# A change to a kernel

A Trainium2 kernel in raw Bass. Each change is traced through the code before it is run; then its result is given, and at the end why.

## The inputs

From the reference program:

~~~python
D_MODEL = 1024
BATCH = 1
SEQ = 256
DEPTH = 2
MEM_LEN = 256
EPS = 1e-6
Q_BLOCK = 128
A_HEADS = 8
A_QK_DIM = 64
A_V_DIM = 2 * A_QK_DIM
A_WIDTH = A_HEADS * A_V_DIM
B_WIDTH = D_MODEL // 2
CONV_W = 3
C_HEADS = 12
C_DIM = 128
C_WIDTH = C_HEADS * C_DIM
X_HEADS = 4
X_DIM = 128
X_WIDTH = X_HEADS * X_DIM
EVEN_MIX = A_WIDTH + B_WIDTH + X_WIDTH
ODD_MIX = C_WIDTH + X_WIDTH
EVEN_IN = 4 * A_WIDTH + 4 * B_WIDTH + 2 * X_WIDTH
ODD_IN = 4 * C_WIDTH + C_HEADS + 2 * X_WIDTH
DEPTH_2 = 1
GRID_W = 64
CTX_LEN = 256
HEAD_DIM = 64
ATTN_HEADS = 8
ATTN_KV_HEADS = 2
GQA_GROUP = ATTN_HEADS // ATTN_KV_HEADS
RET_HEADS = 8
ATTN_WIDTH = ATTN_HEADS * HEAD_DIM
KV_WIDTH = ATTN_KV_HEADS * HEAD_DIM
RET_WIDTH = RET_HEADS * HEAD_DIM
MIX_WIDTH = ATTN_WIDTH + RET_WIDTH
IN_PROJ_WIDTH = ATTN_WIDTH + 2 * KV_WIDTH + 4 * RET_WIDTH
FFN_HIDDEN = -(-8 * D_MODEL // (3 * 256)) * 256
N_MOD = 6
QBLOCK = 128
RET_CHUNK = 128
ROPE_BASE = 10000.0
ATTN_SCALE = HEAD_DIM ** -0.5
def setup_inputs(seed=0):
    out = dict(first_inputs(seed))
    for name, value in second_inputs(seed + 1).items():
        if name != "x":
            out[name + "_2"] = value
    return out
def setup_inputs(seed=0):
    import zlib
    import numpy as np
    out = dict(_drawn_inputs(seed))
    spreads = {}
    factors = {'e_norm_g': 3.112,
     'e_a_q_norm_g': 8.0,
     'e_a_k_norm_g': 8.0,
     'e_a_out_norm_g': 7.789,
     'e_b_conv_b': 8.0,
     'e_x_q_norm_g': 8.0,
     'e_x_k_norm_g': 8.0,
     'e_mem_norm_g': 8.0,
     'o_norm_g': 8.0,
     'o_c_q_norm_g': 8.0,
     'o_c_k_norm_g': 8.0,
     'o_x_q_norm_g': 8.0,
     'o_x_k_norm_g': 8.0,
     'o_mem_norm_g': 8.0,
     'g_post_mix_2': 200.0,
     'g_pre_ffn_2': 86.31,
     'g_post_ffn_2': 190.879,
     'q_norm_g_2': 64.0,
     'k_norm_g_2': 64.0,
     'ctx_2': 3.382,
     'c_ctx_2': 3.86,
     'b_mod_2': 8.0,
     'g_pre_mix_2': 8.0,
     'ret_decay_fwd_2': 8.0,
     'ret_decay_bwd_2': 8.0}
    for name, (base, spread) in spreads.items():
        noise = np.random.default_rng([zlib.crc32(name.encode()), seed]).standard_normal(out[name].shape)
        drawn = base * np.exp(spread * noise) if base else spread * noise
        out[name] = __import__('jax').numpy.asarray(drawn.astype(out[name].dtype))
    for name, factor in factors.items():
        out[name] = (out[name] * factor).astype(out[name].dtype)
    return out
~~~

## The kernel

This version passes the check below. Parts that the changes do not touch are left out, as marked.

~~~python
import math
from contextlib import ExitStack
import numpy as np
import concourse.bass as bass
from concourse import mybir
F32 = mybir.dt.float32
F32R = mybir.dt.float32r
ACT = mybir.ActivationFunctionType
ALU = mybir.AluOpType
AX = mybir.AxisListType
P = 128
D = 1024
T = 256
NT = T // P
KT = D // P
CW = 512
SUBK = 2
RAWK = 4
RAW_SLOTS, SPLIT_SLOTS, LEAD = 3, 4, 3
# ... lines 20 to 22 left out
EVEN_Y, ODD_Y, MIX_Y = 2048, 2048, 1024
BIG = -1e30
ROW = dict(e_norm=0, e_mem=8, o_norm=16, o_mem=24, pre_mix=32, pre_ffn=40, b_mod=48, c=96, c_ctx=104,
           conv_w=112, conv_b=124)
ROW2 = dict(aq=0, ak=1, aon=2, exq=3, exk=4, cq=5, ck=6, oxq=7, oxk=8)
CONST = {}
# ... lines 29 to 31 left out
    parts = {
        "ident": np.eye(P, dtype=np.float32),
        "tri": (p <= t).astype(np.float32),
        "dist": np.concatenate([np.where(p >= t[:, :P], p - t[:, :P], 1e34),
                                np.where(p + P >= t, p + P - t, 1e34)], axis=1).astype(np.float32),
    }
    pos = np.arange(T).reshape(NT, P).T.astype(np.float32)
    parts["expo"] = np.concatenate([pos + 1, T - pos, T - 1 - pos, pos], axis=1)
    at, out = 0, []
# ... lines 41 to 44 left out
    first = np.concatenate(out, axis=1)
    j = np.arange(T).reshape(NT, P).T[:, :, None]
    i = np.arange(T)[None, None, :]
    ret = np.concatenate([np.maximum(i - j, 0).reshape(P, -1), np.maximum(j - i, 0).reshape(P, -1),
                          (0.125 * (1 + (i == j))).reshape(P, -1)], axis=1).astype(np.float32)
    tok = np.arange(T)
# ... lines 51 to 56 left out
    return first, ret, np.ascontiguousarray(np.concatenate([cc, ss], axis=1))
class Step:
    def __init__(self, kind, panel=None, sub=None, h=None, src=None, dst=None, waits=(), xn=None, ready=None,
# ... lines 60 to 62 left out
                 v_evac=None, g=None, rope_done=None, qfb=None, prev_o=None, qkT_sb=None, m_ready=None,
                 am_ready=None, ret_sb=None, gate_ready=None):
        self.kind, self.on, self.free = kind, {}, {}
        self.panel, self.sub, self.h, self.src, self.dst, self.waits = panel, sub, h, src, dst, waits
        self.xn, self.ready, self.key, self.scale, self.bias, self.half = xn, ready, key, scale, bias, half
        self.tile, self.gs, self.c, self.h_evac, self.gate = tile, gs, c, h_evac, gate
        self.gate_tile, self.tiles, self.prev_s, self.part = gate_tile, tiles, prev_s, part
        self.what, self.after, self.rows, self.chunk, self.u, self.ctx = what, after, rows, chunk, u, ctx
        self.prev, self.mod_read, self.bias_done, self.which, self.mod_sb = prev, mod_read, bias_done, which, mod_sb
        self.v_evac, self.g, self.rope_done, self.qfb, self.prev_o = v_evac, g, rope_done, qfb, prev_o
        self.qkT_sb, self.m_ready, self.am_ready, self.ret_sb = qkT_sb, m_ready, am_ready, ret_sb
        self.gate_ready = gate_ready
class Panel:
# ... lines 76 to 84 stand in the diff
class Head:
    def __init__(self, type, g, j, tile, ready, gain=None, rows=None, part=0, base=0, kT_sb=None):
        self.type, self.g, self.j, self.tile, self.ready = type, g, j, tile, ready
        self.gain, self.rows, self.part, self.base, self.kT_sb = gain, rows, part, base, kT_sb
class Plan:
    def __init__(self):
        self.steps = []
        self.count = {}
        self.subs = []
        self.busy = {}
        self.acc_uses = 0
        self.src = {}
        self.tile_ready = {}
# ... lines 98 to 103 stand in the diff
            st.on[n] = self.count[n]
    def step(self, kind, **kw):
        st = Step(kind, **kw)
        self.steps.append(st)
        return st
    def uses(self, st, bank, by):
        st.free[bank] = self.busy.get(bank)
        self.busy[bank] = (by, st.on[by])
    def next_acc(self, st, by):
        st.acc = self.acc_uses % 2
# ... lines 114 to 120 stand in the diff
                 "gate": ("tanh_ready", "gate_ready"), "conv_h": ("v_evac",), "conv_c": ("conv_u",),
# ... lines 122 to 127 left out
        frees = {"norm": "qk_evac", "copy": "v_evac", "gate": "gate_ready", "conv_h": "v_evac", "conv_c": "conv_u",
# ... lines 129 to 164 stand in the diff
        while self.later:
            p = min(self.later)
            for make in self.later.pop(p):
                make()
    def norm_rows(self, src, dst, *waits):
        st = self.step("rows_norm", src=src, dst=dst, waits=waits)
        self.tick(st, "sq_ready", "ms_ready", "rstd_ready", "rows_ready")
        self.uses(st, "scr", "sq_ready")
        return st
    def transposed(self, xn, ready, key, scale, bias=None):
        for half in range(2):
            st = self.step("rows_T", xn=xn, ready=ready, key=key, scale=scale, bias=bias, half=half)
            self.tick(st, "rt_ps", "rt_hi", "rt_lo")
            if bias is not None:
                self.tick(st, "rt_tmp")
                self.uses(st, "scr", "rt_lo")
            self.next_acc(st, "rt_tmp" if bias is not None else "rt_lo")
        self.src[key] = ("rt_lo", st.on["rt_lo"])
# ... lines 183 to 197 stand in the diff
            by = "s_rd" if kind in "AC" else "exp_ready"
            banks = {"A": ("s0", "s1"), "G": ("s0", "s1")}.get(kind, (f"s{h.n % 2}",))
            h.banks = banks
            for b in banks:
                self.uses(h.f2, b, by)
        def f3(part=0):
            st = self.step("PT", h=h, part=part)
            st.p_ready = h.f2.on["p_ready"]
            st.prev_o = self.count.get("o_ps", 0)
            self.tick(st, "PT_ps", "PT_sb")
# ... lines 208 to 213 stand in the diff
            if kind == "A":
# ... lines 215 to 217 left out
            elif kind == "G":
                self.tick(h.f4, "yhi_ready", "y_ready")
                self.uses(h.f4, "o", "y_ready")
# ... lines 221 to 333 stand in the diff
            s = pl.step("forget_rows", g=g, prev=pl.count.get("s_rd", 0))
# ... lines 335 to 389 stand in the diff
    st.v_evac = pl.count["v_evac"]
# ... lines 391 to 393 left out
    pl.load("post_ffn", after=pl.count["o_ps"])
# ... lines 395 to 410 stand in the diff
    pl.tick(st, "sq_ready", "ms_ready", "rstd_ready", "post_done")
    pl.uses(st, "scr", "sq_ready")
# ... lines 413 to 445 stand in the diff
    made = 0
# ... lines 447 to 451 left out
    for st in pl.steps:
# ... lines 453 to 462 left out
    for st in out:
# ... lines 464 to 476 left out
    pl.steps, pl.raws = out, raws
# ... lines 478 to 487 left out
def program(nc, w, out, stop=None):
    first_c, ret_c, rope_c = constants()
    pl = make_plan(stop)
    ctx = ExitStack()
    with ctx:
# ... lines 493 to 506 left out
        g2 = sb("g2", [P, 3072])
        zhi = sb("zhi", [P, 6, T], F32R, at=g2_at)
        zlo = sb("zlo", [P, 6, T], F32R, at=g2_at + 6 * T * 4)
        g0, g1 = sb("g0", [P, 3072]), sb("g1", [P, 3072])
        gates = sb("gates", [P, 16, T])
# ... lines 512 to 514 left out
        qkT = sb("qkT", [P, 2, T])
        ytmp = sb("ytmp", [P, T])
        scr = sb("scr", [P, 1024])
# ... lines 518 to 527 left out
        gain = {n: sb("gain_" + n, [P, 1]) for n in ("A", "ex", "C", "ox", "aon")}
# ... lines 529 to 549 left out
        ident = const("ident")
# ... lines 551 to 559 left out
        qfb = g2[:, 0:2048].rearrange("p (t h f d) -> p t h f d", t=NT, h=8, f=2)
# ... lines 561 to 567 left out
        ret = g0[:, 0:1024].rearrange("p (t n) -> p t n", t=NT)
# ... lines 569 to 572 left out
        acc = ctx.enter_context(nc.psum_tensor("acc", [P, 4, CW], F32))
        spsum = ctx.enter_context(nc.psum_tensor("spsum", [P, 2, CW], F32))
# ... lines 575 to 580 stand in the diff
            return acc[:, 2 * a:2 * a + 2, :].rearrange("p b (c t) -> p (b c) t", t=T)[:, 0:n, :]
# ... lines 582 to 587 left out
        def y_part(k0, n, lo, p0=0, p1=P):
# ... lines 589 to 642 left out
        def _(pe):
            mm, tr = nc.tensor.matmul, nc.tensor.transpose
            def wait(pair):
                if pair:
                    pe.wait_ge(S[pair[0]], pair[1])
            def sub(st):
                s, pan = st.sub, st.sub.panel
                for pair in s.waits:
# ... lines 651 to 654 left out
                if pan.orient == "tok":
                    for t in range(NT):
# ... lines 657 to 663 stand in the diff
                            last = mm(o, lo, whi[:, slot, k, 0:pan.ncols], start=False, stop=z)
                else:
                    for c in range(pan.ncols // P):
# ... lines 667 to 673 stand in the diff
                            last = mm(o, wh, lo, start=False, stop=z, skip_group_check=True)
                last.then_inc(S["sub_done"], 1)
            def setup(st):
                pe.wait_ge(S["loaded_first"], n_first)
                tr(tp[:, 0:P], rows1, ident)
                mm(tp[:, P:P + 16], rows2, ident[0:16, 0:16], is_transpose=True).then_inc(S["cols_ps"], 1)
            def rows_T(st):
                wait(st.free["acc"])
                pe.wait_ge(S["rows_ready"], st.ready)
# ... lines 683 to 787 left out
            def ctx_state(st):
                pe.wait_ge(S["kfb_ready"], st.on["kfb_ready"])
                wait(st.free["o"])
                v = grp("g2", 1).rearrange("p (t n) -> p t n", t=NT)
                for h in range(8):
                    for t in range(NT):
                        last = mm(opsum[:, h * 64:(h + 1) * 64], kfb[:, t, h, :, :], v[:, t, h * 64:(h + 1) * 64],
                                  start=t == 0, stop=t == NT - 1)
                last.then_inc(S["state_ps"], 1)
# ... lines 797 to 812 left out
            def ret_T2(st):
# ... lines 814 to 818 left out
                last.then_inc(S["qkT_ps"], 1)
            def ret_scores(st):
                pe.wait_ge(S["qkT_sb"], st.qkT_sb)
                wait(st.free[f"s{st.h % 2}"])
                p0 = (st.h % 2) * 64
                for j in range(NT):
                    last = mm(spsum[:, st.h % 2, j * T:(j + 1) * T], qkT[p0:p0 + 64, 1, j * P:(j + 1) * P],
                              qkT[p0:p0 + 64, 0, :], start=True, stop=True)
# ... lines 827 to 832 stand in the diff
                    o = opsum[:, i * 64:(i + 1) * 64]
                    for j in range(NT):
                        mm(o, am[:, st.h % 2, j * T + i * P:j * T + (i + 1) * P], v[:, j, :], start=j == 0, stop=False)
                    last = mm(o, qfbT[:, st.h % 2, i * P:(i + 1) * P], sfb[:, st.h, :], start=False, stop=True)
# ... lines 837 to 846 stand in the diff
                    "gqa_kT": gqa_kT, "ret_T": ret_T, "ret_T2": ret_T2, "ret_scores": ret_scores, "ret_pv": ret_pv,
# ... lines 848 to 855 left out
            def wait(pair):
                if pair and pair[1] > 0:
                    act.wait_ge(S[pair[0]], pair[1])
# ... lines 859 to 916 left out
                f(gates[:, st.tile:st.tile + n, :], acct(st.acc, n), ACT.Tanh, scale=0.5).then_inc(S["tanh_ready"], 1)
# ... lines 918 to 979 left out
                    nc.scalar.copy(yhi[b:b + 64, h.tile, :], opsum[b:b + 64, 0:T]).then_inc(S["yhi_ready"], 1)
                else:
                    wait(("ytmp_ready", st.on["ytmp_ready"]))
                    nc.scalar.copy(yhi[:, h.tile, :], ytmp[:, :]).then_inc(S["yhi_ready"], 1)
            def oT(st):
                wait(("ytmp_ready", st.on["ytmp_ready"]))
                nc.scalar.copy(yhi[:, st.h.tile, :], ytmp[:, :]).then_inc(S["yhi_ready"], 1)
# ... lines 987 to 992 left out
            def ctx_state(st):
                wait(("state_ps", 1))
                nc.scalar.mul(sfb, opsum[:, :].rearrange("p (h d) -> p h d", h=8), 0.125).then_inc(S["state_sb"], 1)
# ... lines 996 to 1014 left out
            def ret_decay(st):
                wait(("m_arg", st.on["m_arg"]))
                f(dmat[:, st.h % 2, :], dmat[:, st.h % 2, :], ACT.Exp).then_inc(S["m_exp"], 1)
# ... lines 1018 to 1021 left out
            def ret_norm(st):
                wait(("ret_mid", 1))
                before_squares(st)
                f(scr[:, :], g0[:, 0:1024], ACT.Square).then_inc(S["sq_ready"], 1)
                wait(("ytmp_ready", st.on["ytmp_ready"]))
                nc.scalar.copy(yhi[:, 4:8, :], scr[:, :].rearrange("p (k t) -> p k t", t=T))\
                    .then_inc(S["yhi_ready"], 1)
# ... lines 1029 to 1052 left out
        def _(dve):
            tt, ts, stt = nc.vector.tensor_tensor, nc.vector.tensor_scalar, nc.vector.scalar_tensor_tensor
            chain = [0]
            def wait(pair):
                if pair and pair[1] > 0:
                    dve.wait_ge(S[pair[0]], pair[1])
# ... lines 1059 to 1223 left out
                tt(ylo[:, tile, :], ytmp[:, :], yhi[:, tile, :].bitcast(F32), ALU.subtract).then_inc(S["y_ready"], 1)
            def pv(st):
                h = st.h
                if h.type == "A":
                    wait(("sq_ready", st.on["sq_ready"]))
# ... lines 1229 to 1233 left out
                elif h.type == "G":
                    wait(("yhi_ready", st.on["yhi_ready"]))
                    b = h.base
                    tt(ylo[b:b + 64, h.tile, :], opsum[b:b + 64, 0:T], yhi[b:b + 64, h.tile, :].bitcast(F32),
# ... lines 1238 to 1248 stand in the diff
            def mod(st):
                raw_wait(dve, st.raw)
                if st.u == 0:
                    wait(("cum_out", 16))
                for k in range(RAWK):
                    for v in range(2 if st.ctx else 1):
                        c = scol[:, 8 * v + RAWK * st.u + k:8 * v + RAWK * st.u + k + 1]
                        src = raw[:, st.raw.i % RAW_SLOTS, k, :]
                        if st.u == 0 and k == 0:
                            ins = ts(macc[:, v, :], src, c, None, ALU.mult)
                        else:
                            ins = stt(macc[:, v, :], src, c, macc[:, v, :], ALU.mult, ALU.add)
                        if k == RAWK - 1 and v == (1 if st.ctx else 0):
                            ins.then_inc(S["mod_read"], 1)
                            wait(("mod_read", st.on["mod_read"]))
                        elif v == (1 if st.ctx else 0):
                            link(ins)
            def mod_bias(st):
                wait(("bias_in", 16 * st.on["bias_in"]))
                tt(macc[0:1, 0, :], macc[0:1, 0, :], macc[0:1, 1, :], ALU.add).then_inc(S["bias_done"], 1)
# ... lines 1269 to 1360 left out
            def decayed(dst, src, e, done):
# ... lines 1362 to 1365 left out
                last.then_inc(S[done], 1)
            def ctx_state(st):
                wait(("dec_exp", 1))
                wait(("v_evac", st.v_evac))
                decayed(kfb, grp("g2", 0), 2, "kfb_ready")
            def ret_q(st):
                wait(("state_ps", 1))
                wait(("rope_done", st.rope_done))
                decayed(qfb, grp("g1", 0), 0, "qfb_ready")
            def ret_decay(st):
# ... lines 1376 to 1381 stand in the diff
                wait(("s_ps", st.on["s_ps"]))
                wait(("m_ready", st.m_ready))
                wait(("o_ps", st.prev_o))
                tt(am[:, st.h % 2, :], spsum[:, st.h % 2, :], dmat[:, st.h % 2, :], ALU.mult)\
                    .then_inc(S["am_ready"], 1)
            def ret_norm(st):
                r = heads_of(g0[:, 0:1024], 16, 64)
                mean = stat(st, 0)[:, 0:16]
                wait(("ret_sb", st.ret_sb))
                link(nc.vector.tensor_reduce(mean, r, AX.X, ALU.add))
                link(ts(mean, mean, 1.0 / 64, None, ALU.mult))
                tt(r, r, across(mean, [P, 16, 64]), ALU.subtract).then_inc(S["ret_mid"], 1)
                wait(("sq_ready", st.on["sq_ready"]))
                link(nc.vector.tensor_reduce(stat(st, 0)[:, 0:16], heads_of(scr[:, :], 16, 64), AX.X, ALU.add))
                mean_rstd(st, 16, 64)
                tt(r, r, across(stat(st, 2)[:, 0:16], [P, 16, 64]), ALU.mult).then_inc(S["rn_ready"], 1)
# ... lines 1398 to 1404 stand in the diff
                wait(("sq_ready", st.on["sq_ready"]))
                mean_rstd(st, NT, D)
                wait(("mod_sb", st.mod_sb))
# ... lines 1408 to 1412 left out
            def evac_ffb(st):
# ... lines 1414 to 1436 left out
        def _(pool):
            def wait(pair):
                if pair and pair[1] > 0:
                    pool.wait_ge(S[pair[0]], pair[1])
# ... lines 1441 to 1461 left out
            def load(st):
# ... lines 1463 to 1467 left out
                elif st.what == "ctx":
                    pool.dma_start(rows_of["g2"], w["ctx_2"].rearrange("b (t p) d -> p (b t) d", p=P)).then_inc(s, 16)
                elif st.what == "rope":
                    pool.dma_start(g2[:, 2048:2304], w["const_rope"]).then_inc(s, 16)
# ... lines 1472 to 1475 left out
                else:
# ... lines 1477 to 1483 stand in the diff
            def ret_decay(st):
                wait(("m_exp", st.on["m_exp"]))
                m = dmat[:, st.h % 2, :]
# ... lines 1487 to 1493 stand in the diff
                    does[st.kind](st)
# ... lines 1495 to 1513 left out
    named.update(const_first=first_c, const_ret=ret_c, const_rope=rope_c)
# ... lines 1515 to 1523 left out
~~~

## The check

Each version is built for the chip and then run in the instruction-level simulator with its race detector on. The run must end, and the outputs must be finite and agree with the reference within bounds. A version can fail by a data race, a semaphore race, a deadlock, NaN or inf, wrong values, a read of memory that it has not written, or a refusal by the build. The simulator fills memory that was never written with NaN and refuses most reads of bytes that still belong to an earlier tile. The race detector takes semaphore waits and drains, with what follows from them, as order. Queue order serves between TensorE's matmuls and transposes, except in the row-tile case below; on another engine it does not order a compute instruction's write after an earlier compute instruction's read, whatever the distance. It also counts as data races, when nothing orders them, two engines on one PSUM bank and 32-partition quadrant, reads included; two matmuls from different row tiles of one tiling mode into one bank and quadrant; and two Pool instructions in which different Q7 cores both read or both write the same 16 partitions, the cores being counted from each operand's start partition. A wait on an engine's compute instruction covers its earlier compute instructions. Most reads of SBUF or PSUM bytes last written under another tensor's name are refused, padding included.

## Change 1, to the kernel above

~~~diff
--- before.py
+++ after.py
@@ -76,9 +76,9 @@
     def __init__(self, w, col, ncols, src, orient, kts):
         self.w, self.col, self.ncols, self.src, self.orient, self.kts = w, col, ncols, src, orient, kts
 class Sub:
-    def __init__(self, i, panel, k0, nk, waits):
+    def __init__(self, i, panel, k0, nk, first, last, waits):
         self.i, self.panel, self.k0, self.nk, self.waits = i, panel, k0, nk, waits
-        self.last = k0 + nk >= panel.kts
+        self.first, self.last = first, last
 class Load:
     def __init__(self, i, w, row, nk, col, ncols, read):
         self.i, self.w, self.row, self.nk, self.col, self.ncols, self.read = i, w, row, nk, col, ncols, read
@@ -98,6 +98,9 @@
         self.later = {}
         self.pos = 0
         self.heads = 0
+        self.gated = {}
+        self.chunks = []
+        self.pending = {}
     def tick(self, st, *names):
         for n in names:
             self.count[n] = self.count.get(n, 0) + 1
@@ -114,7 +117,7 @@
         st.free["acc"] = self.busy.get(("acc", st.acc))
         self.busy[("acc", st.acc)] = (by, st.on[by])
         self.acc_uses += 1
-    def panel(self, w, col, ncols, src, evac, orient="tok", kts=KT, **kw):
+    def panel(self, w, col, ncols, src, evac, orient="tok", kts=KT, opened=False, order=None, **kw):
         pan = Panel(w, col, ncols, src, orient, kts)
         ev = Step("evac_" + evac, panel=pan, **kw)
         ticks = {"norm": ("sq_ready", "ms_ready", "rstd_ready", "qk_evac"), "copy": ("v_evac",),
@@ -129,36 +132,50 @@
                  "conv_b": "v_evac", "conv_z": "gate_ready", "resid": "resid_done", "forget": "forget_in",
                  "rope": "rope_done", "normrope": "norm_mid", "ctxkv": "v_evac", "latkv": "v_evac",
                  "mix": "v_evac", "ffa": "gate_ready", "ffb": "ytmp_ready"}
+        pan.ev, pan.ticks, pan.frees = ev, ticks[evac], frees[evac]
         pan.acc = self.acc_uses % 2
         pan.free_acc = self.busy.get(("acc", pan.acc))
         self.acc_uses += 1
-        for k0 in range(0, kts, SUBK):
-            nk = min(SUBK, kts - k0)
+        pan.done = 0
+        if not opened:
+            for a, b in order or [(0, kts)]:
+                self.parts(pan, a, b)
+        return ev
+    def parts(self, pan, first, end):
+        for k0 in range(first, end, SUBK):
+            nk = min(SUBK, end - k0)
+            first = pan.done == 0
+            pan.done += nk
             waits = []
-            if k0 == 0:
+            if first:
                 waits += [pan.free_acc] if pan.free_acc else []
-                waits += [self.src[src]] if src in self.src else []
-            if src == "y":
+                waits += [self.src[pan.src]] if pan.src in self.src else []
+            if pan.src == "y":
                 waits.append(("y_ready", max(self.tile_ready[k] for k in range(k0, k0 + nk))))
-            sub = Sub(len(self.subs), pan, k0, nk, waits)
+            sub = Sub(len(self.subs), pan, k0, nk, first, pan.done == pan.kts, waits)
             self.subs.append(sub)
             self.steps.append(Step("sub", sub=sub))
             if sub.last:
+                ev = pan.ev
                 ev.done, ev.acc = len(self.subs), pan.acc
-                self.tick(ev, *ticks[evac])
-                self.busy[("acc", pan.acc)] = (frees[evac], ev.on[frees[evac]])
-                scr_by = {"norm": "ms_ready", "rope": "rope_done", "normrope": "rope_done", "ctxkv": "rope_done",
-                          "latkv": "rope_done", "ffb": "y_ready"}.get(evac)
+                self.tick(ev, *pan.ticks)
+                self.busy[("acc", pan.acc)] = (pan.frees, ev.on[pan.frees])
+                scr_by = {"evac_norm": "ms_ready", "evac_rope": "rope_done", "evac_normrope": "rope_done",
+                          "evac_ctxkv": "rope_done", "evac_latkv": "rope_done", "evac_ffb": "y_ready"}.get(ev.kind)
                 if scr_by:
                     self.uses(ev, "scr", scr_by)
                 self.steps.append(ev)
+                if ev.kind in ("evac_gate", "evac_conv_z"):
+                    for k in range(ev.tile, ev.tile + pan.ncols // P):
+                        self.gated[k] = ev.on["gate_ready"]
+                if ev.dst:
+                    assert not self.pending.get(ev.dst[0]), ev.dst
+                if ev.kind == "evac_ffb":
+                    for k in ev.tiles:
+                        self.tile_ready[k] = ev.on["y_ready"]
             for make in self.later.pop(self.pos, []):
                 make()
             self.pos += 1
-        if evac == "ffb":
-            for k in kw["tiles"]:
-                self.tile_ready[k] = ev.on["y_ready"]
-        return ev
     def at(self, pos, make):
         self.later.setdefault(max(pos, self.pos), []).append(make)
     def flush(self):
@@ -183,15 +200,16 @@
     def head(self, h, pos):
         h.n = self.heads
         self.heads += 1
+        self.pending[h.g] = self.pending.get(h.g, 0) + 1
         kind = h.type
         def f1():
             h.f1 = self.step("qkT", h=h, prev_s=self.count.get("s_ps", 0))
             self.tick(h.f1, "qkT_ps", "qkT_sb")
             self.uses(h.f1, "tp", "qkT_sb")
-        def f2():
+        def f2(transposes_due=0):
             h.f2 = self.step("scores", h=h)
             h.f2.qkT_sb = self.count["qkT_sb"]
-            h.f2.prev_pt = self.count.get("PT_ps", 0)
+            h.f2.prev_pt = self.count.get("PT_ps", 0) + transposes_due
             self.tick(h.f2, "s_ps", "mx_ready", "exp_ready", "p_ready")
             if kind in "AC":
                 self.tick(h.f2, "s_rd")
@@ -208,6 +226,7 @@
             self.uses(st, "tp", "PT_sb")
             h.f3 = st
         def f4():
+            self.pending[h.g] -= 1
             h.f4 = self.step("pv", h=h)
             h.f4.PT_sb = h.f3.on["PT_sb"]
             self.tick(h.f4, "o_ps")
@@ -221,113 +240,140 @@
                 self.tile_ready[h.tile] = h.f4.on["y_ready"]
             else:
                 self.tick(h.f4, "ytmp_ready", "yhi_ready", "y_ready")
+                h.f4.gate_ready = self.gated[h.tile]
                 self.uses(h.f4, "o", "ytmp_ready")
                 self.tile_ready[h.tile] = h.f4.on["y_ready"]
         def f5():
             h.f5 = self.step("oT", h=h)
             h.f5.on_ready = h.f4.on["on_ready"]
+            h.f5.gate_ready = self.gated[h.tile]
             self.tick(h.f5, "oT_ps", "ytmp_ready", "yhi_ready", "y_ready")
             self.uses(h.f5, "tp", "ytmp_ready")
             self.tile_ready[h.tile] = h.f5.on["y_ready"]
-        if kind != "G" or h.part == 0:
-            self.at(pos + 1, f1)
-        self.at(pos + 2, f2)
-        self.at(pos + 4, f3)
-        if kind == "G":
-            self.at(pos + 4, lambda: f3(1))
-        self.at(pos + 5, f4)
+        def due(at, make):
+            if pos is not None:
+                self.at(pos + at, make)
+        due(1, f1)
+        due(2, f2)
+        due(5 if kind == "A" else 4, f3)
+        due(6 if kind == "A" else 5, f4)
         if kind == "A":
-            self.at(pos + 7, f5)
-        return pos + 4
+            due(8, f5)
+        return f1, f2, f3, f4
+    def grouped(self, heads, pos):
+        fs = [self.head(h, None) for h in heads]
+        def beside(i):
+            if i > 0:
+                fs[i - 1][2](0)
+            if i < len(heads):
+                fs[i][1](i > 0)
+            if i > 0:
+                fs[i - 1][2](1)
+            if i + 1 < len(heads) and heads[i + 1].part == 0:
+                fs[i + 1][0]()
+            if i > 0:
+                fs[i - 1][3]()
+        self.at(pos, fs[0][0])
+        for i in range(len(heads) + 1):
+            self.at(pos + 1 + i, lambda i=i: beside(i))
+        return pos + 1 + len(heads)
     def residual(self):
         return [(n, self.count[n]) for n in ("resid_done", "post_done") if n in self.count]
     def load(self, what, after=0, rows=0):
         st = self.step("load", what=what, after=after, rows=rows)
         self.tick(st, "loaded_" + what)
         return st
-    def mod(self, chunk, ctx, gate):
-        prev = self.count.get("mod_ps", 0)
-        for u in range(KT // RAWK):
+    def mod(self, pos, chunk, ctx=False, gate=False):
+        pos = max(pos, self.pos) + max(pos, self.pos) % 2
+        def read(u):
+            if u == 0 and gate:
+                st = self.step("mod_bias_in", chunk=chunk, prev=self.count.get("mod_ps", 0))
+                self.tick(st, "bias_in")
             st = self.step("mod", chunk=chunk, u=u, ctx=ctx)
             self.tick(st, "mod_read")
-        if gate:
-            st = self.step("mod_bias", chunk=chunk, prev=prev)
-            self.tick(st, "bias_in", "bias_done")
-        st = self.step("mod_out", chunk=chunk, ctx=ctx, gate=gate, mod_read=self.count["mod_read"],
-                       bias_done=self.count.get("bias_done", 0))
-        self.tick(st, "mod_ps", "mod_sb")
-        self.uses(st, "tp", "mod_sb")
-        return st
+        def out():
+            if gate:
+                st = self.step("mod_bias", chunk=chunk)
+                st.on["bias_in"] = self.count["bias_in"]
+                self.tick(st, "bias_done")
+            st = self.step("mod_out", chunk=chunk, ctx=ctx, gate=gate, mod_read=self.count["mod_read"],
+                           bias_done=self.count.get("bias_done", 0))
+            self.tick(st, "mod_ps", "mod_sb")
+            self.uses(st, "tp", "mod_sb")
+            self.chunks.append(chunk)
+        self.at(pos, lambda: read(0))
+        self.at(pos + 2, lambda: read(1))
+        self.at(pos + 4, out)
+        return pos + 6
 def make_plan(stop=None):
     pl = Plan()
+    def heads(kind, g, evs, base, n, tile0, gap=4, **kw):
+        ready = [(s, e.on[s]) for e in evs for s in ("qk_evac", "v_evac") if s in e.on]
+        for j in range(n):
+            pl.head(Head(kind, g, j, tile0 + j, ready, **kw), base)
+            base += gap
+        return base
     pl.step("setup")
     st = pl.norm_rows("g0", "g0", ("loaded_g0", 16))
     pl.transposed("g0", st.on["rows_ready"], "x", ROW["e_norm"])
     stm = pl.norm_rows("h", "h", ("loaded_h", 16))
     pl.transposed("h", stm.on["rows_ready"], "side", ROW["e_mem"])
-    def heads(kind, g, evs, base, n, tile0, **kw):
-        ready = []
-        for e in evs:
-            for s in ("qk_evac", "v_evac", "rope_done"):
-                if s in e.on:
-                    ready.append((s, e.on[s]))
-        for j in range(n):
-            base = pl.head(Head(kind, g, j, tile0 + j, ready, **kw), base)
-        return base
     W = "e_w_in"
+    evs = [pl.panel(W, 0, CW, "x", "norm", gs=64, dst=("g0", 0)),
+           pl.panel(W, 1024, CW, "x", "norm", gs=64, dst=("g0", 1)),
+           pl.panel(W, 2048, CW, "x", "copy", dst=("g0", 2))]
+    b = heads("A", "g0", evs, pl.pos, 4, 0)
     pl.panel(W, 3072, CW, "x", "gate", "col", tile=0)
+    evs = [pl.panel(W, 512, CW, "x", "norm", gs=64, dst=("g1", 0)),
+           pl.panel(W, 1536, CW, "x", "norm", gs=64, dst=("g1", 1)),
+           pl.panel(W, 2560, CW, "x", "copy", dst=("g1", 2))]
+    b = heads("A", "g1", evs, max(b, pl.pos), 4, 4)
     pl.panel(W, 3584, CW, "x", "gate", "col", tile=4)
-    e0 = [pl.panel(W, 0, CW, "x", "norm", gs=64, dst=("g0", 0)),
-          pl.panel(W, 1024, CW, "x", "norm", gs=64, dst=("g0", 1)),
-          pl.panel(W, 2048, CW, "x", "copy", dst=("g0", 2))]
-    b = heads("A", "g0", e0, pl.pos, 4, 0)
-    e1 = [pl.panel(W, 512, CW, "x", "norm", gs=64, dst=("g1", 0)),
-          pl.panel(W, 1536, CW, "x", "norm", gs=64, dst=("g1", 1)),
-          pl.panel(W, 2560, CW, "x", "copy", dst=("g1", 2))]
+    evs = [pl.panel(W, 6144, CW, "x", "norm", gs=128, dst=("g0", 0)),
+           pl.panel("e_w_mem_kv", 0, CW, "side", "norm", gs=128, dst=("g0", 1)),
+           pl.panel("e_w_mem_kv", CW, CW, "side", "copy", dst=("g0", 2))]
+    b = heads("X", "g0", evs, max(b, pl.pos), 4, 12, gain="ex")
     pl.panel(W, 6656, CW, "x", "gate", "col", tile=12)
-    b = heads("A", "g1", e1, max(b, pl.pos), 4, 4)
     ch = pl.panel(W, 4096, CW, "x", "conv_h", "col")
     pl.panel(W, 4608, CW, "x", "conv_c", "col", h_evac=ch.on["v_evac"])
-    ex = [pl.panel(W, 6144, CW, "x", "norm", gs=128, dst=("g0", 0)),
-          pl.panel("e_w_mem_kv", 0, CW, "side", "norm", gs=128, dst=("g0", 1)),
-          pl.panel("e_w_mem_kv", CW, CW, "side", "copy", dst=("g0", 2))]
-    b = heads("X", "g0", ex, max(b, pl.pos), 4, 12, gain="ex")
-    pl.transposed("h", stm.on["rows_ready"], "side", ROW["o_mem"])
     pl.panel(W, 5120, CW, "x", "conv_b", "col")
     ev = pl.panel(W, 5632, CW, "x", "conv_z", "col", tile=8)
     st = pl.step("conv", gate=ev.on["gate_ready"], v_evac=pl.count["v_evac"])
     pl.tick(st, "ytmp_ready", "yhi_ready", "y_ready")
     for k in range(8, 12):
         pl.tile_ready[k] = st.on["y_ready"]
-    eo = [pl.panel("o_w_mem_kv", 0, CW, "side", "norm", gs=128, dst=("g1", 1)),
-          pl.panel("o_w_mem_kv", CW, CW, "side", "copy", dst=("g1", 2))]
-    pl.flush()
+    pl.transposed("h", stm.on["rows_ready"], "side", ROW["o_mem"])
     pl.load("x", rows=pl.count["rt_ps"])
     for c in range(2):
         pl.panel("e_w_out", c * CW, CW, "y", "resid", kts=EVEN_Y // P, c=c)
+    assert not pl.later
     if stop == 1:
         pl.step("store")
         return finish(pl)
     st = pl.norm_rows("h", "gates", *pl.residual())
+    evs = [pl.panel("o_w_mem_kv", CW, CW, "side", "copy", dst=("g1", 2))]
     pl.transposed("gates", st.on["rows_ready"], "x", ROW["o_norm"])
+    evs.append(pl.panel("o_w_mem_kv", 0, CW, "side", "norm", gs=128, dst=("g1", 1)))
+    pl.tile_ready = {}
     W = "o_w_in"
     pl.panel(W, 6144, 12, "x", "forget")
     st = pl.step("forget_sum")
     pl.tick(st, "logf_ready", "cum_ps", "cum_sb", "cum_sb2", "cum_out")
     pl.uses(st, "o", "cum_sb2")
-    eo.append(pl.panel(W, 6156, CW, "x", "norm", gs=128, dst=("g1", 0)))
+    evs.append(pl.panel(W, 6156, CW, "x", "norm", gs=128, dst=("g1", 0)))
+    b = heads("X", "g1", evs, pl.pos, 4, 12, gain="ox")
     pl.panel(W, 6668, CW, "x", "gate", "col", tile=12)
-    b = heads("X", "g1", eo, pl.pos, 4, 12, gain="ox")
-    mods = [(0, True, False), (1, True, False), (2, True, False), (3, True, False)]
+    m = pl.pos
+    for chunk in range(4):
+        m = pl.mod(m, chunk, ctx=True) + 2
     for g in range(3):
         buf = ("g2", "g0", "g1")[g]
-        pl.panel(W, 4608 + CW * g, CW, "x", "gate", "col", tile=4 * g)
-        if g >= 1:
-            pl.mod(*mods.pop(0))
         evs = [pl.panel(W, CW * g, CW, "x", "norm", gs=128, dst=(buf, 0)),
                pl.panel(W, 1536 + CW * g, CW, "x", "norm", gs=128, dst=(buf, 1))]
-        if g >= 1:
-            pl.mod(*mods.pop(0))
+        if g == 2:
+            assert not pl.pending["g2"]
+            pl.load("ctx", after=pl.count["o_ps"])
+            pl.load("rope", after=pl.count["o_ps"])
         evs.append(pl.panel(W, 3072 + CW * g, CW, "x", "copy", dst=(buf, 2)))
         masked = {}
         def make_rows(g=g, masked=masked):
@@ -335,55 +381,67 @@
             pl.tick(s, "rows_in", "mask0", "mask1")
             masked["mask1"] = s.on["mask1"]
         b = max(b, pl.pos)
-        pl.at(b, make_rows)
+        pl.at(b - 1, make_rows)
         b = heads("C", buf, evs, b, 4, 4 * g, rows=masked)
-    pl.load("ctx", after=pl.count["o_ps"])
-    st = pl.norm_rows("g2", "g2", ("loaded_ctx", 16))
+        if g == 2:
+            st = pl.norm_rows("g2", "g2", ("loaded_ctx", 16))
+            pl.step("rope_tables")
+        pl.panel(W, 4608 + CW * g, CW, "x", "gate", "col", tile=4 * g)
+    assert pl.chunks == [0, 1, 2, 3] and not pl.pending["g0"]
     pl.step("mod_cols", which="mix", mod_sb=pl.count["mod_sb"])
     pl.transposed("g2", st.on["rows_ready"], "side", "ctx_A", "ctx_B")
-    pl.load("rope", after=pl.count["o_ps"])
-    pl.step("rope_tables")
-    W = "w_in_2"
-    pl.panel(W, 512, 256, "side", "ctxkv")
-    pl.panel(W, 1280, CW, "side", "copy", dst=("g2", 0))
-    pl.panel(W, 1792, CW, "side", "copy", dst=("g2", 1))
-    pl.flush()
+    pl.load("post_mix", after=pl.count["o_ps"])
+    m = pl.pos
+    for chunk in range(4, 10):
+        m = pl.mod(m, chunk, gate=chunk < 6)
+    V = "w_in_2"
+    pl.panel(V, 512, 256, "side", "ctxkv")
+    pl.panel(V, 1280, CW, "side", "copy", dst=("g2", 0))
     for c in range(2):
-        pl.panel("o_w_out", c * CW, CW, "y", "resid", kts=ODD_Y // P, c=c)
+        pl.panel("o_w_out", c * CW, CW, "y", "resid", kts=ODD_Y // P, c=c, order=[(12, 16), (0, 12)])
+    assert not any(pl.pending.values())
     if stop == 2:
+        pl.flush()
         pl.step("store")
         return finish(pl)
     pl.load("ret", after=pl.count["o_ps"])
-    pl.load("post_mix", after=pl.count["o_ps"])
+    st = pl.norm_rows("h", "gates", *pl.residual())
     pl.step("decays")
-    st = pl.step("ctx_state")
-    pl.tick(st, "kfb_ready", "state_ps", "state_sb")
-    st.v_evac = pl.count["v_evac"]
-    pl.uses(st, "o", "state_sb")
-    st = pl.norm_rows("h", "gates", *pl.residual())
+    pl.panel(V, 1792, CW, "side", "copy", dst=("g2", 1))
+    v_evac = pl.count["v_evac"]
     pl.transposed("gates", st.on["rows_ready"], "x", "mix_A", "mix_B")
-    evs = [pl.panel(W, 512, 256, "x", "latkv"), pl.panel(W, 0, CW, "x", "normrope")]
-    st = pl.step("gqa_kT", ready=[("rope_done", evs[0].on["rope_done"])])
+    def ctx_state():
+        st = pl.step("ctx_state", v_evac=v_evac)
+        pl.tick(st, "kfb_ready", "state_ps", "state_sb")
+        pl.uses(st, "o", "state_sb")
+    pl.at(pl.pos + 1, ctx_state)
+    pl.tile_ready = {}
+    lat = pl.panel(V, 512, 256, "x", "latkv")
+    q = pl.panel(V, 0, CW, "x", "normrope")
+    st = pl.step("gqa_kT", ready=[("rope_done", lat.on["rope_done"])])
     pl.tick(st, "kT_ps", "kT_sb")
     pl.uses(st, "tp", "kT_sb")
-    kT_sb = st.on["kT_sb"]
-    b = pl.pos
-    ready = [("rope_done", evs[1].on["rope_done"]), ("v_evac", evs[0].on["v_evac"])]
+    ready = [("rope_done", q.on["rope_done"]), ("v_evac", lat.on["v_evac"])]
+    gqa = []
     for j in range(4):
         for part in range(2):
             hd = part * 4 + j
-            b = pl.head(Head("G", "g0", j, hd // 2, ready, part=part, base=(hd % 2) * 64, kT_sb=kT_sb), b)
-    rq = [pl.panel(W, 768, CW, "x", "rope", dst=("g1", 0)),
-          pl.panel(W, 1280, CW, "x", "rope", dst=("g1", 1)),
-          pl.panel(W, 1792, CW, "x", "copy", dst=("g1", 2))]
-    pl.panel(W, 2304, CW, "x", "gate", "col", tile=4)
-    for a in ((4, False, True), (5, False, True), (6, False, False), (7, False, False), (8, False, False),
-              (9, False, False)):
-        pl.mod(*a)
+            gqa.append(Head("G", "g0", j, hd // 2, ready, part=part, base=(hd % 2) * 64, kT_sb=st.on["kT_sb"]))
+    pl.grouped(gqa, pl.pos + 1)
+    rq = [pl.panel(V, 768, CW, "x", "rope", dst=("g1", 0)),
+          pl.panel(V, 1280, CW, "x", "rope", dst=("g1", 1)),
+          pl.panel(V, 1792, CW, "x", "copy", dst=("g1", 2))]
+    assert not pl.pending["g0"]
+    retention(pl, rq, pl.pos)
+    pl.panel(V, 2304, CW, "x", "gate", "col", tile=4)
+    outs = [pl.panel("w_out_2", c * CW, CW, "y", "mix", kts=MIX_Y // P, c=c, opened=True) for c in range(2)]
+    for o in outs:
+        pl.parts(o.panel, 0, 4)
     pl.flush()
-    retention(pl, rq)
-    for c in range(2):
-        pl.panel("w_out_2", c * CW, CW, "y", "mix", kts=MIX_Y // P, c=c)
+    for o in outs:
+        pl.parts(o.panel, 4, 8)
+    assert pl.chunks == list(range(10))
+    pl.tile_ready = {}
     st = pl.step("post", which=0, mod_sb=pl.count["mod_sb"])
     pl.tick(st, "sq_ready", "ms_ready", "rstd_ready", "post_done")
     pl.uses(st, "scr", "sq_ready")
@@ -395,16 +453,13 @@
     st = pl.norm_rows("h", "gates", *pl.residual())
     pl.step("mod_cols", which="ffn", mod_sb=pl.count["mod_sb"])
     pl.transposed("gates", st.on["rows_ready"], "x", "ffn_A", "ffn_B")
+    pl.mod(pl.mod(pl.pos + 8, 10, gate=True), 11, gate=True)
     for j in range(0, FFN, CW):
         n = min(CW, FFN - j)
         slot = (j // CW) % 2
         a = pl.panel("w_ffn_in", j, n, "x", "ffa", "col", tile=4 * slot)
         pl.panel("w_ffn_in", FFN + j, n, "x", "ffb", "col", gate_tile=4 * slot, gate=a.on["gate_ready"],
                  tiles=list(range(j // P, (j + n) // P)))
-        if j == CW:
-            pl.mod(10, False, True)
-        if j == 2 * CW:
-            pl.mod(11, False, True)
     for c in range(2):
         pl.panel("w_ffn_out", c * CW, CW, "y", "mix", kts=FFN // P, c=c)
     st = pl.step("post", which=1, mod_sb=pl.count["mod_sb"])
@@ -413,33 +468,56 @@
     st.v_evac = pl.count["v_evac"]
     pl.step("store")
     return finish(pl)
-def retention(pl, rq):
-    st = pl.step("ret_q", rope_done=pl.count["rope_done"])
-    pl.tick(st, "qfb_ready")
+def retention(pl, rq, pos):
     ready = [("rope_done", rq[1].on["rope_done"]), ("v_evac", rq[2].on["v_evac"])]
-    for h in range(8):
-        m = pl.step("ret_decay", h=h)
-        pl.tick(m, "m_arg", "m_exp", "m_ready")
-        if h % 2 == 0:
-            a = pl.step("ret_T", h=h, prev_s=pl.count["s_ps"], ready=ready, qfb=st.on["qfb_ready"])
+    qfb = {}
+    decay, score, out = {}, {}, {}
+    def ret_q():
+        st = pl.step("ret_q", rope_done=pl.count["rope_done"])
+        pl.tick(st, "qfb_ready")
+        qfb["ready"] = st.on["qfb_ready"]
+    def ret_decay(h):
+        st = decay[h] = pl.step("ret_decay", h=h)
+        st.am_read = score[h - 2].on["am_ready"] if h >= 2 else 0
+        pl.tick(st, "m_arg", "m_exp", "m_ready")
+    def beside(h):
+        if h < 8 and h % 2 == 0:
+            a = pl.step("ret_T", h=h, prev_s=pl.count["s_ps"], ready=ready)
             pl.tick(a, "qkT_ps", "qkT_sb")
             pl.uses(a, "tp", "qkT_sb")
-            a2 = pl.step("ret_T2", h=h, prev_o=pl.count["o_ps"], qfb=a.qfb)
-            pl.tick(a2, "qkT_ps", "qkT_sb")
-            pl.uses(a2, "tp", "qkT_sb")
-        s = pl.step("ret_scores", h=h, prev_o=pl.count["o_ps"] - (h >= 2), qkT_sb=pl.count["qkT_sb"], m_ready=m.on["m_ready"])
-        pl.tick(s, "s_ps", "am_ready")
-        pl.uses(s, f"s{h % 2}", "am_ready")
-        o = pl.step("ret_pv", h=h, am_ready=s.on["am_ready"])
-        pl.tick(o, "o_ps", "ret_sb")
-        pl.uses(o, "o", "ret_sb")
-    st = pl.step("ret_norm", ret_sb=pl.count["ret_sb"], gate_ready=pl.count["gate_ready"])
-    pl.tick(st, "ret_mid", "sq_ready", "ms_ready", "rstd_ready", "rn_ready", "rt_ps", "ytmp_ready", "yhi_ready",
-            "y_ready")
-    pl.next_acc(st, "ytmp_ready")
-    pl.uses(st, "scr", "y_ready")
-    for k in range(4, 8):
-        pl.tile_ready[k] = st.on["y_ready"]
+            qkT_sb = a.on["qkT_sb"]
+            qfb["qkT"] = qkT_sb
+        if h > 0:
+            o = out[h - 1] = pl.step("ret_pv", h=h - 1, am_ready=score[h - 1].on["am_ready"], qkT_sb=qfb["T2"])
+            pl.tick(o, "o_ps", "ret_sb")
+            pl.uses(o, "o", "ret_sb")
+        if h < 8 and h % 2 == 0:
+            a = pl.step("ret_T2", h=h, prev_o=pl.count["o_ps"], qfb=qfb["ready"])
+            pl.tick(a, "qkT_ps", "qkT_sb")
+            qfb["T2"] = a.on["qkT_sb"]
+            pl.uses(a, "tp", "qkT_sb")
+        if h < 8:
+            prev_o = out[h - 2].on["o_ps"] if h >= 2 else pl.count["o_ps"]
+            s = score[h] = pl.step("ret_scores", h=h, prev_o=prev_o, qkT_sb=qfb["qkT"], m_ready=decay[h].on["m_ready"])
+            pl.tick(s, "s_ps", "am_ready")
+            pl.uses(s, f"s{h % 2}", "am_ready")
+        if h + 2 < 8:
+            ret_decay(h + 2)
+    def ret_norm():
+        st = pl.step("ret_norm", ret_sb=pl.count["ret_sb"], gate_ready=pl.count["gate_ready"])
+        pl.tick(st, "ret_mid", "sq_ready", "ms_ready", "rstd_ready", "rn_ready", "rt_ps", "ytmp_ready", "yhi_ready",
+                "y_ready")
+        pl.uses(st, "s0", "ytmp_ready")
+        pl.uses(st, "s1", "ytmp_ready")
+        pl.uses(st, "scr", "y_ready")
+        for k in range(4, 8):
+            pl.tile_ready[k] = st.on["y_ready"]
+    ret_decay(0)
+    ret_decay(1)
+    ret_q()
+    for h in range(9):
+        pl.at(pos + h, lambda h=h: beside(h))
+    pl.at(pos + 9, ret_norm)
 def finish(pl):
     out = []
     n = len(pl.subs)
@@ -575,6 +653,7 @@
         tp = ctx.enter_context(nc.psum_tensor("tp", [P, CW], F32))
         opsum = ctx.enter_context(nc.psum_tensor("opsum", [P, CW], F32))
         S = {n: ctx.enter_context(nc.semaphore(n)) for n in SEMS}
+        spt = spsum[:, :, :].rearrange("p b (c t) -> p (b c) t", t=T)
         def acc2(a, n=CW):
             return acc[:, 2 * a:2 * a + 2, 0:n]
         def acct(a, n=4):
@@ -657,7 +736,7 @@
                         o = acc[:, 2 * pan.acc + t, 0:pan.ncols]
                         for k in range(s.nk):
                             hi, lo = operand(pan.src, s.k0 + k)
-                            a, z = s.k0 + k == 0, s.k0 + k == pan.kts - 1
+                            a, z = s.first and k == 0, s.last and k == s.nk - 1
                             hi, lo = hi[:, t * P:(t + 1) * P], lo[:, t * P:(t + 1) * P]
                             mm(o, hi, whi[:, slot, k, 0:pan.ncols], start=a, stop=False)
                             mm(o, hi, wlo[:, slot, k, 0:pan.ncols], start=False, stop=False)
@@ -667,7 +746,7 @@
                         o = acct(pan.acc)[:, c, :]
                         for k in range(s.nk):
                             hi, lo = operand(pan.src, s.k0 + k)
-                            a, z = s.k0 + k == 0 and c % 2 == 0, s.k0 + k == pan.kts - 1
+                            a, z = s.first and k == 0 and c % 2 == 0, s.last and k == s.nk - 1
                             wh, wl = (t[:, slot, k, c * P:(c + 1) * P] for t in (whi, wlo))
                             mm(o, wh, hi, start=a, stop=False, skip_group_check=True)
                             mm(o, wl, hi, start=False, stop=False, skip_group_check=True)
@@ -827,6 +906,7 @@
                 last.then_inc(S["s_ps"], 1)
             def ret_pv(st):
                 pe.wait_ge(S["am_ready"], st.am_ready)
+                pe.wait_ge(S["qkT_sb"], st.qkT_sb)
                 wait(st.free["o"])
                 v = grp("g1", 2).rearrange("p (t n) -> p t n", t=NT)[:, :, st.h * 64:(st.h + 1) * 64]
                 for i in range(NT):
@@ -837,10 +917,11 @@
                 last.then_inc(S["o_ps"], 1)
             def ret_norm(st):
                 pe.wait_ge(S["rn_ready"], st.on["rn_ready"])
-                wait(st.free["acc"])
+                wait(st.free["s0"])
+                wait(st.free["s1"])
                 for k in range(4):
                     for t in range(NT):
-                        last = tr(acct(st.acc)[:, k, t * P:(t + 1) * P], ret[:, t, k * P:(k + 1) * P], ident)
+                        last = tr(spt[:, k, t * P:(t + 1) * P], ret[:, t, k * P:(k + 1) * P], ident)
                 last.then_inc(S["rt_ps"], 1)
             does = {"sub": sub, "setup": setup, "rows_T": rows_T, "qkT": qkT_, "scores": scores, "PT": PT, "pv": pv,
                     "oT": oT, "mod_out": mod_out, "forget_sum": forget_sum, "ctx_state": ctx_state,
@@ -1238,11 +1319,15 @@
                        ALU.subtract).then_inc(S["y_ready"], 1)
                 else:
                     wait(("o_ps", st.on["o_ps"]))
+                    wait(("y_ready", st.on["y_ready"] - 1))
+                    wait(("gate_ready", st.gate_ready))
                     stt(ytmp[:, :], opsum[:, 0:T], 0.5, gates[:, h.tile, :], ALU.mult, ALU.mult)\
                         .then_inc(S["ytmp_ready"], 1)
                     to_lo(st, h.tile)
             def oT(st):
                 wait(("oT_ps", st.on["oT_ps"]))
+                wait(("y_ready", st.on["y_ready"] - 1))
+                wait(("gate_ready", st.gate_ready))
                 stt(ytmp[:, :], tp[:, 0:T], gain["aon"][:, :], gates[:, st.h.tile, :], ALU.mult, ALU.mult)\
                     .then_inc(S["ytmp_ready"], 1)
                 to_lo(st, st.h.tile)
@@ -1376,6 +1461,7 @@
                 h = st.h
                 dve.wait_ge(S["loaded_ret"], 16)
                 m = dmat[:, h % 2, :]
+                wait(("am_ready", st.am_read))
                 link(ts(m, rett[:, 1, :], lg[:, 8 + h:9 + h], None, ALU.mult))
                 stt(m, rett[:, 0, :], lg[:, h:h + 1], m, ALU.mult, ALU.add).then_inc(S["m_arg"], 1)
             def ret_scores(st):
@@ -1398,7 +1484,7 @@
                 wait(("rt_ps", st.on["rt_ps"]))
                 z = scr[:, :].rearrange("p (k t) -> p k t", t=T)
                 wait(("gate_ready", st.gate_ready))
-                stt(z, acct(st.acc), 0.5, gates[:, 4:8, :], ALU.mult, ALU.mult).then_inc(S["ytmp_ready"], 1)
+                stt(z, spt, 0.5, gates[:, 4:8, :], ALU.mult, ALU.mult).then_inc(S["ytmp_ready"], 1)
                 wait(("yhi_ready", st.on["yhi_ready"]))
                 tt(ylo[:, 4:8, :], z, yhi[:, 4:8, :].bitcast(F32), ALU.subtract).then_inc(S["y_ready"], 1)
             def post(st):
@@ -1477,7 +1563,7 @@
                     i = st.what == "post_ffn"
                     pool.dma_start(post_gain[i], w["g_post_ffn_2" if i else "g_post_mix_2"].to_broadcast([P, D]))\
                         .then_inc(s, 16)
-            def mod_bias(st):
+            def mod_bias_in(st):
                 wait(("mod_ps", st.prev))
                 pool.dma_start(macc[0:1, 1, :], w["b_mod_2"][:, st.chunk * CW:(st.chunk + 1) * CW])\
                     .then_inc(S["bias_in"], 16)
@@ -1487,7 +1573,7 @@
                 nc.gpsimd.tensor_tensor(m, m, rett[:, 2, :], ALU.mult).then_inc(S["m_ready"], 1)
             nc.gpsimd.memset(half_neg[:, :], -0.5).then_inc(S["setup_pool"], 1)
             pool.wait_ge(S["setup_pool"], 1)
-            does = {"forget_sum": forget_sum, "forget_rows": forget_rows, "load": load, "mod_bias": mod_bias,
+            does = {"forget_sum": forget_sum, "forget_rows": forget_rows, "load": load, "mod_bias_in": mod_bias_in,
                     "ret_decay": ret_decay}
             for st in pl.steps:
                 if st.kind in does:
~~~

### Trace

1. Inventory in diff order.
- `Sub`: gains `first`/`last`.
- `Plan`: gains `gated`, `chunks`, `pending`; `panel` splits off `parts`, with `opened` and `order`.
- `head`: returns its closures; A heads move PT/pv/oT to +5/+6/+8; `grouped` interleaves the G heads.
- `mod`: queued by position; `mod_bias_in` (Pool DMA into `macc[0:1, 1, :]`) splits from `mod_bias` (DVE).
- `make_plan`: reordered panels, loads, `ctx_state`, transposes, `o_w_out` k order, opened `w_out_2` panels.
- `retention`: pipelined over `dmat`, `am`, `qkT`, `qfbT`; `ret_norm` moves from acc to `spt`, banks s0 and s1.
- Emitters: start/stop flags, one `qkT_sb` wait on PE, DVE waits on `y_ready`, `gate_ready`, `am_ready`.

2. Do the new flags still bracket each accumulation? `first = pan.done == 0` is computed after `range(first, end, SUBK)` has been evaluated, so the reused name is harmless. For `order=[(12, 16), (0, 12)]` the subs are k0=12 (first), 14, 0, 2, ..., 10 (done=16, last). PE starts at k=12 and stops at k=11. In the col orientation, `c % 2 == 0` opens each bank once and the odd c finds clear bits and overwrites; that is the first_mm idiom which the Trainium skill's PSUM page gives. Closed.

3. Can two opened panels share a bank? `outs` takes consecutive `acc_uses`, so acc a uses banks 2a and 2a+1 and the other panel uses the other pair. Nothing inside `flush()` takes an acc, because `ret_norm` now uses `spt`. The second panel's `free_acc` is the finished gate panel's `gate_ready`. Closed.

4. Positions, even layer. g0 panels take 0-11; A heads at 12, 16, 20, 24; the gate panel 12-15 sets `gated[0..3]` at 15. The first oT is at 20, so the lookup exists. The last g0 pv is at 30. g1 panels take 16-27, heads 28-40, gate tile 4 28-31, first oT 36. X panels into g0 begin at 32; their first evac at 35 finds `pending["g0"]` zero. X heads at 44-56, pv 49-61; the gate of tile 12 ends at 47. Conv panels reach 64, so `later` is empty before `e_w_out`. Neither an assert nor a missing key appears.

5. Odd layer. `e_w_out` ends at 80; side copy, side norm, forget and norm reach 96. X heads run 96-108, last pv 109; their gate is at 99 and first pv at 101. Group 0 uses g2: panels 100-111, heads 112-124, last pv 129. Group 1 uses g0: panels 116-127, last pv 145. Group 2 uses g1: panels 132-143, last pv 161. At 140 the ctx load asserts pending g2: 129 has passed, and `after=o_ps` orders the DMA after PE's reads. Mask rows come at 112, 128, 144, after the prior group's last scores at 126 and 142. At 148 g0 is free (145).

6. Does `o_w_out` ask for an unready y tile? Panel c=0 takes 156-163. Tiles 12-15 come from the X heads; tiles 8,9 are asked at 162 and 10,11 at 163. Tile 11's pv is emitted at 161. The producer precedes the consumer in the PE stream, so no cycle forms. `tile_ready` was emptied before the X heads, so no stale even-layer value is used.

7. Mods. Chunks 0-3 read at 100, 108, 116, 124, with the last out at 128; the assert at 148 holds. Chunks 4-9 start at 148, 154, ..., 178, outs 152 ... 182. Is the bias DMA ordered against chunk 3's use of `macc[:, 1, :]`? `mod_bias_in` waits `mod_ps >= 4`, and that matmul followed DVE's writes. Chunk 5 waits `mod_ps >= 5`, which followed `bias_done`, DVE's read of the bias. Non-ctx mods touch only v=0. DVE then waits `16 * st.on["bias_in"]` with `on` set from the count at out time: 16, then 32, each before another bias is started. Closed.

8. G heads in `grouped`. For i=1: PT(0,part 0), scores(1), PT(0,part 1), the next qkT only if head 2 has part 0 (it has), pv(0). The p buffer of head 1 must not overwrite head 0's before part 1: `prev_pt` is the count plus 1. PE's scores(1) does not wait for p, so PE reaches PT part 1, whose tp is freed by part 0's earlier PT_sb step. No wait loop is visible. qkT for head 2 follows scores(1), with prev_s counting it. The last pv lands at 194, and the assert is at 196.

9. `ctx_state` is emitted at 177, with `v_evac` captured after the side copy into g2. `ret_q` rewrites g2[0:2048] only after `state_ps`, which covers PE's read of v; kfb's DVE read of g2 precedes it through `kfb_ready`.

10. Retention, h=0: ret_T (qkT 1), T2 (2), scores 0, decay 2. h=1: pv 0 waits T2, scores 1, decay 3. h=2: ret_T with prev_s after scores 1, pv 1 (still the first T2), T2 with prev_o after pv 1, scores 2 with prev_o = pv 0. So am slot 0 is protected and qfbT is read before its overwrite. Decay 2 rewrites dmat slot 0 after `am_ready` of score 0, the DVE read. h=7 takes slot 1 and waits pv 5; h=8 emits pv 7 alone. Same-engine write after read has its explicit wait.

11. `ret_norm` at spt: `free["s0"]` and `free["s1"]` are the am_ready counts of scores 6 and 7. DVE reads both banks after `rt_ps`. `gate_ready` is counted when the step is emitted in `flush`, after the gate panel at 196-199. `parts(0, 4)` asks tiles 0-3, all G outputs; `parts(4, 8)` follows ret_norm's y_ready.

12. New DVE waits `y_ready - 1`: every visible increment before it belongs to an earlier step on DVE, so it cannot block. They order the ytmp rewrite after to_lo and the ACT copy.

13. Unseen: where `post_gain`, `rett` and the rope tables other than the loaded `const_rope` lie, and whether PE's ret_T reads the dropped `qfb`. The printed ret_T2 still receives `qfb`. The early post_mix load waits o_ps and stands behind asserts on g0. Nothing printed shows an overlap.

14. Weighing: no fault follows from the printed lines. The riskiest new access is decay h+2 rewriting `dmat` under the pipelined retention, closed by `wait(("am_ready", st.am_read))`; next is p in `grouped`, closed by `transposes_due`. The remaining risk lies in unseen aliases of early loads. The forecast is a pass.

Verdict before the run: it passes the check (chance of passing: 73 in 100).

### Result

The version passed the check.

## Why change 1 passed

A near version failed with a data race:

~~~text
RaceCondition: Single-core race (core 0)
READ(gates_63) without proper synchronization with prior op WRITE(gates_63) which is DVE instruction #528, but this READ is only synchronized with DVE instructions through #526.
Prior Instruction I-9373 : DVE TensorScalarPtr wait:S[tanh_ready]>=7 out=[dt.float32@gates_63_set+1024:[[4096, 128], [1, 1024]]] in=[dt.float32@gates_63_set+1024:[[4096, 128], [1, 1024]], 1, dt.float32@acc_set:[[2048, 128], [1, 1024]]] op0=AluOpType.add reverse0=False op1=AluOpType.mult reverse1=False apply_transpose=False is_tensor_scalar_addr=False is_scalar_tensor_tensor=True is_tensor_tensor_scan=False negate_second_output=False  update:S[gate_ready]++1
[cut]
~~~

From that version to this one (the hunks that bear on the fault; 3 others are left out):

~~~diff
--- before.py
+++ after.py
@@ -99,4 +99,5 @@
         self.pos = 0
         self.heads = 0
+        self.gated = {}
         self.chunks = []
         self.pending = {}
@@ -165,4 +166,7 @@
                     self.uses(ev, "scr", scr_by)
                 self.steps.append(ev)
+                if ev.kind in ("evac_gate", "evac_conv_z"):
+                    for k in range(ev.tile, ev.tile + pan.ncols // P):
+                        self.gated[k] = ev.on["gate_ready"]
                 if ev.dst:
                     assert not self.pending.get(ev.dst[0]), ev.dst
@@ -237,4 +241,5 @@
             else:
                 self.tick(h.f4, "ytmp_ready", "yhi_ready", "y_ready")
+                h.f4.gate_ready = self.gated[h.tile]
                 self.uses(h.f4, "o", "ytmp_ready")
                 self.tile_ready[h.tile] = h.f4.on["y_ready"]
@@ -242,4 +247,5 @@
             h.f5 = self.step("oT", h=h)
             h.f5.on_ready = h.f4.on["on_ready"]
+            h.f5.gate_ready = self.gated[h.tile]
             self.tick(h.f5, "oT_ps", "ytmp_ready", "yhi_ready", "y_ready")
             self.uses(h.f5, "tp", "ytmp_ready")
@@ -1313,4 +1321,5 @@
                     wait(("o_ps", st.on["o_ps"]))
                     wait(("y_ready", st.on["y_ready"] - 1))
+                    wait(("gate_ready", st.gate_ready))
                     stt(ytmp[:, :], opsum[:, 0:T], 0.5, gates[:, h.tile, :], ALU.mult, ALU.mult)\
                         .then_inc(S["ytmp_ready"], 1)
@@ -1319,4 +1328,5 @@
                 wait(("oT_ps", st.on["oT_ps"]))
                 wait(("y_ready", st.on["y_ready"] - 1))
+                wait(("gate_ready", st.gate_ready))
                 stt(ytmp[:, :], tp[:, 0:T], gain["aon"][:, :], gates[:, st.h.tile, :], ALU.mult, ALU.mult)\
                     .then_inc(S["ytmp_ready"], 1)
~~~

The easiest place to break is the product with `gates`. `evac_gate` writes `gates` on DVE, and DVE reads it in `pv` and `oT`. The change moves each head group's gate panel to just after its heads are queued. In odd group 1 the `tile=4` panel takes positions 128 to 131. The first head's `pv` comes at 133, while the previous `pv`, head 124's, was at 129. So `wait(("y_ready", st.on["y_ready"] - 1))` reaches only work older than the gate write.

`self.gated[k] = ev.on["gate_ready"]` and `wait(("gate_ready", st.gate_ready))` close the gap. The near version lacks both. Its message names a DVE write of 1024 elements at offset 1024, which is tiles 4 to 7, behind `S[tanh_ready]>=7`. The read is ordered only through #526 and the write is #528. The reader is cut; likely it is the group 1 `pv`.

The rule comes from the message, and the Trainium skill's VectorE page agrees: the DRAIN does not make a same-engine read-after-write safe. In the kernel before the change the gate panels of the A and C heads preceded their groups' norm and copy panels, whose later DVE waits likely covered the write; those lines are left out.

On a chip. No chip run of this version is shown, and a pass in the simulator leaves that open.

The trace in hindsight. The forecast was right, but no step tests the `gate_ready` waits in `pv` and `oT`. Step 4 checks only that "the lookup exists", and step 12 covers `y_ready - 1` alone. The position walk in steps 4 and 5 and the slot walk in step 10 carried the verdict.

Step 5 has one false number. "last pv 109" should be 113, since the X head at 108 adds 5. It stays on the safe side of what depends on it: 113 is before 132. The mask rows do come at 112, 128 and 144: `pl.at(b - 1, make_rows)` asks for one position earlier, but `at` takes `max(pos, self.pos)`, and `self.pos` is already `b`.

Step 13 rested on left-out lines. The pass settles its doubts about `qfb` in `ret_T` and about overlaying loads, for the simulator.

To carry over. When a producer step moves next to its consumer on the same VectorE queue, check that the consumer waits on a count at or after that write; a wait on an older step of the engine does not cover it.
